# Gated linear attention rebuilt on 128-token blocks: log-decay tables, score mask, state recurrence and their on-chip buffers

A Trainium2 kernel in Tile, reviewed for correctness before it was run.

## The reference

~~~python
import math
import jax, jax.numpy as jnp
from jax import lax
import numpy as np
D_MODEL = 1024
BATCH = 1
SEQ = 1024
DEPTH = 2
MEM_LEN = 256
EPS = 1e-6
GLA_HEADS = 4
GLA_DV = 96
GLA_DK = 48
GLA_QK = GLA_HEADS * GLA_DK
GLA_WIDTH = GLA_HEADS * GLA_DV
GLA_GATE_RANK = 16
GLA_TAU = 16.0
GLA_CHUNK = 64
CONV_WIDTH = 256
CONV_K = 3
MLA_HEADS = 6
MLA_NOPE = 64
MLA_ROPE = 32
MLA_V = 64
MLA_Q_RANK = 256
MLA_KV_RANK = 256
MLA_WIDTH = MLA_HEADS * MLA_V
ROPE_BASE = 10000.0
Q_BLOCK = 128
D_MIX = GLA_WIDTH + CONV_WIDTH + MLA_WIDTH
MEM_HEADS = 4
MEM_HEAD_DIM = 128
MEM_INNER = MEM_HEADS * MEM_HEAD_DIM
IN_SPLITS = (GLA_QK, GLA_QK, GLA_WIDTH, GLA_GATE_RANK, GLA_WIDTH,
             CONV_WIDTH, CONV_WIDTH, CONV_WIDTH, CONV_WIDTH,
             MLA_Q_RANK, MLA_KV_RANK, MLA_ROPE, MLA_WIDTH)
IN_WIDTH = sum(IN_SPLITS)
kernel_name = 'hybrid_gla_shortconv_mla_memory_trunk'
def _split_points():
    pts, acc = [], 0
    for s in IN_SPLITS[:-1]:
        acc += s
        pts.append(acc)
    return pts
def rms_norm(x, g):
    xf = x.astype(jnp.float32)
    y = xf * lax.rsqrt(jnp.mean(xf * xf, axis=-1, keepdims=True) + EPS)
    return (y * g.astype(jnp.float32)).astype(x.dtype)
def rope_tables(positions):
    inv_freq = 1.0 / (ROPE_BASE ** (jnp.arange(0, MLA_ROPE, 2, dtype=jnp.float32) / MLA_ROPE))
    ang = positions.astype(jnp.float32)[..., None] * inv_freq
    return jnp.cos(ang), jnp.sin(ang)
def apply_rope(x, cos, sin):
    half = MLA_ROPE // 2
    xf = x.astype(jnp.float32)
    x1, x2 = xf[..., :half], xf[..., half:]
    c, s = cos[:, :, None, :], sin[:, :, None, :]
    return jnp.concatenate([x1 * c - x2 * s, x2 * c + x1 * s], axis=-1).astype(x.dtype)
def gla_chunked(q, k, v, log_a):
    B, S, H, dk = q.shape
    dv = v.shape[-1]
    C = GLA_CHUNK
    N = S // C
    def chunks(t):
        return t.astype(jnp.float32).reshape(B, N, C, H, t.shape[-1]).transpose(0, 3, 1, 2, 4)
    qf = chunks(q) * (dk ** -0.5)
    kf, vf, la = chunks(k), chunks(v), chunks(log_a)
    b = jnp.cumsum(la, axis=3)
    b_last = b[:, :, :, -1:, :]
    q_dec = qf * jnp.exp(b)
    k_inv = kf * jnp.exp(-b)
    k_end = kf * jnp.exp(b_last - b)
    mask = jnp.tril(jnp.ones((C, C), dtype=bool))
    A = jnp.einsum('bhncd,bhnjd->bhncj', q_dec, k_inv)
    A = jnp.where(mask, A, 0.0)
    o_intra = jnp.einsum('bhncj,bhnjv->bhncv', A, vf)
    U = jnp.einsum('bhncd,bhncv->bhndv', k_end, vf)
    decay = jnp.exp(b_last[:, :, :, 0, :])
    def step(state, inp):
        u, d = inp
        return d[..., None] * state + u, state
    init = jnp.zeros((B, H, dk, dv), jnp.float32)
    _, s_prev = lax.scan(step, init, (U.transpose(2, 0, 1, 3, 4), decay.transpose(2, 0, 1, 3)))
    s_prev = s_prev.transpose(1, 2, 0, 3, 4)
    o_inter = jnp.einsum('bhncd,bhndv->bhncv', q_dec, s_prev)
    o = o_intra + o_inter
    return o.transpose(0, 2, 3, 1, 4).reshape(B, S, H, dv)
def causal_attention_blocks(q, k, v, scale):
    B, S, H, D = q.shape
    Dv = v.shape[-1]
    nb = S // Q_BLOCK
    qb = q.reshape(B, nb, Q_BLOCK, H, D).transpose(1, 0, 2, 3, 4)
    key_pos = jnp.arange(S)
    def one_block(args):
        qblk, start = args
        s = jnp.einsum('bqhd,bkhd->bhqk', qblk, k).astype(jnp.float32) * scale
        qpos = start + jnp.arange(Q_BLOCK)
        allowed = key_pos[None, :] <= qpos[:, None]
        s = jnp.where(allowed, s, -1e30)
        p = jax.nn.softmax(s, axis=-1).astype(v.dtype)
        return jnp.einsum('bhqk,bkhd->bqhd', p, v)
    out = lax.map(one_block, (qb, jnp.arange(nb) * Q_BLOCK))
    return out.transpose(1, 0, 2, 3, 4).reshape(B, S, H, Dv)
def hybrid_mixer(xn, cos, sin, w_in, gla_w_gate, gla_b_gate, gla_norm, conv_w,
                 mla_q_norm, mla_w_uq, mla_kv_norm, mla_w_ukv, w_out):
    B, S, _ = xn.shape
    proj = xn @ w_in
    (gq, gk, gv, glr, ggate, cc, cb, ch, cgate,
     cq, ckv, kr, mgate) = jnp.split(proj, _split_points(), axis=-1)
    z = glr @ gla_w_gate + gla_b_gate
    log_a = (jax.nn.log_sigmoid(z.astype(jnp.float32)) / GLA_TAU).reshape(B, S, GLA_HEADS, GLA_DK)
    o_gla = gla_chunked(gq.reshape(B, S, GLA_HEADS, GLA_DK),
                        gk.reshape(B, S, GLA_HEADS, GLA_DK),
                        gv.reshape(B, S, GLA_HEADS, GLA_DV), log_a)
    o_gla = rms_norm(o_gla, gla_norm).astype(xn.dtype).reshape(B, S, GLA_WIDTH)
    o_gla = o_gla * jax.nn.silu(ggate)
    u = cc * ch
    conv = lax.conv_general_dilated(u, conv_w[:, None, :].astype(u.dtype), window_strides=(1,),
                                    padding=[(CONV_K - 1, 0)],
                                    dimension_numbers=('NWC', 'WIO', 'NWC'),
                                    feature_group_count=CONV_WIDTH)
    o_conv = cb * conv * jax.nn.silu(cgate)
    qh = (rms_norm(cq, mla_q_norm) @ mla_w_uq).reshape(B, S, MLA_HEADS, MLA_NOPE + MLA_ROPE)
    q_full = jnp.concatenate([qh[..., :MLA_NOPE], apply_rope(qh[..., MLA_NOPE:], cos, sin)], axis=-1)
    kvh = (rms_norm(ckv, mla_kv_norm) @ mla_w_ukv).reshape(B, S, MLA_HEADS, MLA_NOPE + MLA_V)
    k_rope = apply_rope(kr.reshape(B, S, 1, MLA_ROPE), cos, sin)
    k_full = jnp.concatenate([kvh[..., :MLA_NOPE],
                              jnp.broadcast_to(k_rope, (B, S, MLA_HEADS, MLA_ROPE))], axis=-1)
    v_mla = kvh[..., MLA_NOPE:]
    o_mla = causal_attention_blocks(q_full, k_full, v_mla, 1.0 / math.sqrt(MLA_NOPE + MLA_ROPE))
    o_mla = o_mla.reshape(B, S, MLA_WIDTH) * jax.nn.silu(mgate)
    return jnp.concatenate([o_gla, o_conv, o_mla], axis=-1) @ w_out
def memory_cross_attention(hn, mem, norm_mem, wq, wk, wv, wo):
    B, S, _ = hn.shape
    M = mem.shape[1]
    memn = rms_norm(mem, norm_mem)
    q = (hn @ wq).reshape(B, S, MEM_HEADS, MEM_HEAD_DIM)
    k = (memn @ wk).reshape(B, M, MEM_HEADS, MEM_HEAD_DIM)
    v = (memn @ wv).reshape(B, M, MEM_HEADS, MEM_HEAD_DIM)
    s = jnp.einsum('bshd,bmhd->bhsm', q, k).astype(jnp.float32) / math.sqrt(MEM_HEAD_DIM)
    p = jax.nn.softmax(s, axis=-1).astype(v.dtype)
    o = jnp.einsum('bhsm,bmhd->bshd', p, v).reshape(B, S, MEM_INNER)
    return o @ wo
def setup_inputs(seed: int = 0) -> dict:
    key = jax.random.key(seed)
    ks = jax.random.split(key, 24)
    f32 = jnp.float32
    def dense(k, fan_in, fan_out):
        return jax.random.normal(k, (DEPTH, fan_in, fan_out), f32) * (fan_in ** -0.5)
    def gain(k, n):
        return 1.0 + 0.02 * jax.random.normal(k, (DEPTH, n), f32)
    x = jax.random.normal(ks[0], (BATCH, SEQ, D_MODEL), f32)
    mem = jax.random.normal(ks[1], (BATCH, MEM_LEN, D_MODEL), f32)
    offset = jax.random.randint(ks[2], (BATCH, 1), 0, 1024, dtype=jnp.int32)
    positions = jnp.arange(SEQ, dtype=jnp.int32)[None, :] + offset
    return {
        'x': x,
        'mem': mem,
        'positions': positions,
        'norm_mix': gain(ks[3], D_MODEL),
        'w_in': dense(ks[4], D_MODEL, IN_WIDTH),
        'gla_w_gate': dense(ks[5], GLA_GATE_RANK, GLA_QK),
        'gla_b_gate': 0.02 * jax.random.normal(ks[6], (DEPTH, GLA_QK), f32),
        'gla_norm': gain(ks[7], GLA_DV),
        'conv_w': jax.random.normal(ks[8], (DEPTH, CONV_K, CONV_WIDTH), f32) * (CONV_K ** -0.5),
        'mla_q_norm': gain(ks[9], MLA_Q_RANK),
        'mla_w_uq': dense(ks[10], MLA_Q_RANK, MLA_HEADS * (MLA_NOPE + MLA_ROPE)),
        'mla_kv_norm': gain(ks[11], MLA_KV_RANK),
        'mla_w_ukv': dense(ks[12], MLA_KV_RANK, MLA_HEADS * (MLA_NOPE + MLA_V)),
        'w_out': dense(ks[13], D_MIX, D_MODEL),
        'norm_xattn': gain(ks[14], D_MODEL),
        'norm_mem': gain(ks[15], D_MODEL),
        'mem_wq': dense(ks[16], D_MODEL, MEM_INNER),
        'mem_wk': dense(ks[17], D_MODEL, MEM_INNER),
        'mem_wv': dense(ks[18], D_MODEL, MEM_INNER),
        'mem_wo': dense(ks[19], MEM_INNER, D_MODEL),
        'norm_final': 1.0 + 0.02 * jax.random.normal(ks[20], (D_MODEL,), f32),
    }
def reference(x, mem, positions, norm_mix, w_in, gla_w_gate, gla_b_gate, gla_norm, conv_w,
              mla_q_norm, mla_w_uq, mla_kv_norm, mla_w_ukv, w_out, norm_xattn, norm_mem,
              mem_wq, mem_wk, mem_wv, mem_wo, norm_final):
    cos, sin = rope_tables(positions)
    h = x
    for l in range(DEPTH):
        h = h + hybrid_mixer(rms_norm(h, norm_mix[l]), cos, sin, w_in[l], gla_w_gate[l],
                             gla_b_gate[l], gla_norm[l], conv_w[l], mla_q_norm[l], mla_w_uq[l],
                             mla_kv_norm[l], mla_w_ukv[l], w_out[l])
        h = h + memory_cross_attention(rms_norm(h, norm_xattn[l]), mem, norm_mem[l],
                                       mem_wq[l], mem_wk[l], mem_wv[l], mem_wo[l])
    return rms_norm(h, norm_final)
_drawn_inputs = setup_inputs
def setup_inputs(seed=0):
    import zlib
    import numpy as np
    out = dict(_drawn_inputs(seed))
    spreads = {}
    factors = {'gla_b_gate': 8.0,
     'gla_norm': 5.538,
     'mla_q_norm': 8.0,
     'mla_kv_norm': 8.0,
     'norm_xattn': 8.0,
     'norm_mem': 8.0,
     'norm_final': 2.95}
    for name, (base, spread) in spreads.items():
        noise = np.random.default_rng([zlib.crc32(name.encode()), seed]).standard_normal(out[name].shape)
        drawn = base * np.exp(spread * noise) if base else spread * noise
        out[name] = __import__('jax').numpy.asarray(drawn.astype(out[name].dtype))
    for name, factor in factors.items():
        out[name] = (out[name] * factor).astype(out[name].dtype)
    return out
~~~

## The kernel before

This version passed the check below.

Parts that the change does not touch are left out, as marked.

~~~python
import math
from contextlib import ExitStack
import numpy as np
import concourse.bass as bass
import concourse.tile as tile
from concourse import mybir
from concourse._compat import with_exitstack
F32 = mybir.dt.float32
F32R = mybir.dt.float32r
I32 = mybir.dt.int32
U32 = mybir.dt.uint32
AF = mybir.ActivationFunctionType
ALU = mybir.AluOpType
AX = mybir.AxisListType
P = 128
D = 1024
S = 1024
NT = S // P
KT = D // P
DEPTH = 2
MEM = 256
EPS = 1e-6
DK = 48
DV = 96
CH = 64
NCHUNK = S // CH
TAU = 16.0
HEADS = 6
MHEADS = 4
SCALE = 1.0 / math.sqrt(96)
XSCALE = 1.0 / math.sqrt(128)
NWIN = 25
NEG = -1e30
def weave(*gens):
    live = [[g, n, 0.0] for g, n in gens]
    while live:
        for item in list(live):
            item[2] += item[1]
            while item[2] >= 1.0:
                item[2] -= 1.0
                try:
                    next(item[0])
                except StopIteration:
                    live.remove(item)
                    break
def chain(*gens):
    for g in gens:
        yield from g
def run(g):
    for _ in g:
        pass
BUFS = {"s": 64, "p": 9, "pt": 4, "tq": 1}
BANKS = {"mm": 1, "S": 4, "t": 2, "v": 1}
PAIR = {
    "q1": ("t", "mm"), "k1": ("v", "S"), "gv": ("S", "v"), "gg": ("S", "v"), "mg": ("mm", "t"),
    "conv0": ("mm", "S"), "conv1": ("S", "t"), "lat0": ("mm", "S"), "lat1": ("v", "t"),
    "op": ("S", "t"), "xo": ("t", "S"), "xq0": ("S", "t"), "xq": ("mm", "S"), "mk": ("mm", "t"),
    "mv": ("mm", "S"), "fin": ("v", "t"),
}
ON_VECTOR = {
# ... lines 61 to 63 left out
class Trunk:
    def __init__(self, ctx, tc, A, depth=DEPTH, dbg=None):
# ... lines 66 to 70 left out
        self.cp = ctx.enter_context(tc.tile_pool(name="cp", bufs=1))
        self.sp = ctx.enter_context(tc.tile_pool(name="sp", bufs=1))
        self.wp = ctx.enter_context(tc.tile_pool(name="wp", bufs=1))
        self.mp = ctx.enter_context(tc.tile_pool(name="mp", bufs=1))
        self.dp = ctx.enter_context(tc.tile_pool(name="dp", bufs=1, space=bass.MemoryType.DRAM))
        self.pp = ctx.enter_context(tc.tile_pool(name="pp", bufs=1, space=bass.MemoryType.PSUM))
    def g(self, name, dtype=F32, tag="s", shape=None):
        return self.sp.tile(shape or [P, 512], dtype, tag=tag, bufs=BUFS[tag], name=name)
# ... lines 79 to 82 left out
    def psum(self, tag, name, shape=None):
        return self.pp.tile(shape or [P, 512], F32, tag=tag, bufs=BANKS[tag], name=name)
    def small(self, name, n=4):
        return self.mp.tile([P, n], F32, tag="small", bufs=16, name=name)
    def wraw(self, ap, shape, name):
        raw = self.wp.tile(shape, F32, tag="wr", bufs=2, name=name + "_r")
        self.nc.sync.dma_start(raw, ap)
        return raw
    def wsplit(self, raw, shape, name, eng=None, pin=False):
        hi = self.wp.tile(shape, F32R, tag="w", bufs=6, name=name + "_h")
        lo = self.wp.tile(shape, F32R, tag="w", bufs=6, name=name + "_l")
# ... lines 94 to 98 left out
        for a in range(0, n, step):
            b = slice(a, a + step)
            self.sub(eng or self.nc.gpsimd, lo[:, b], raw[:, b], hi[:, b])
        return hi, lo
# ... lines 103 to 107 left out
    def pick(self, what, n):
        return self.nc.vector if n % 4 in ON_VECTOR[what] else self.nc.gpsimd
    def sub(self, eng, lo, src, hi):
        eng.tensor_tensor(lo, src, hi.bitcast(F32), op=ALU.subtract)
    def mul(self, eng, out, a, b):
        eng.tensor_tensor(out, a, b, op=ALU.mult)
    def split(self, hi, lo, src, g=None, eng=None):
        nc = self.nc
        eng = eng or nc.vector
        if g is None:
            nc.scalar.copy(hi, src)
            self.sub(eng, lo, src, hi)
        else:
            nc.scalar.activation(hi, src, AF.Copy, scale=g)
            nc.vector.scalar_tensor_tensor(lo, src, g, hi.bitcast(F32), op0=ALU.mult, op1=ALU.subtract)
    def setup(self):
        nc, A, cp = self.nc, self.A, self.cp
        nc.scalar.preload_act_table_set("natural_log_exp_and_others")
        self.ident = cp.tile([P, P], F32, name="ident")
        nc.sync.dma_start(self.ident, A["c_ident"])
        one = self.g("one", tag="pt", shape=[P, P])
        nc.vector.memset(one, 1.0)
        self.ones = cp.tile([P, P], F32R, name="ones")
        nc.vector.tensor_copy(self.ones, one)
        self.eps = cp.tile([P, 1], F32, name="eps")
        nc.vector.memset(self.eps, EPS)
        self.gains = cp.tile([P, A["gains"].shape[1]], F32, name="gains")
        nc.sync.dma_start(self.gains, A["gains"])
    def setup2(self):
        nc, A, cp = self.nc, self.A, self.cp
        self.tri = cp.tile([P, P], F32, name="tri")
        nc.sync.dma_start(self.tri, A["c_tri"])
        self.gmask = cp.tile([P, P], F32, name="gmask")
        nc.sync.dma_start(self.gmask, A["c_gmask"])
        self.cmask = cp.tile([P, 256], F32, name="cmask")
        nc.sync.dma_start(self.cmask, A["c_cmask"])
        dup = self.g("dupr", tag="pt", shape=[P, P])
        nc.sync.dma_start(dup, A["c_dup"])
        self.dup = cp.tile([P, P], F32R, name="dup")
        nc.vector.tensor_copy(self.dup, dup)
        self.atb = []
        for i in range(2):
            a = cp.tile([P, 2 * P], F32, name=f"atb{i}")
            nc.gpsimd.memset(a, 0.0)
            self.atb.append(a)
        self.atn = 0
    def gain(self, l, what, i=0):
        off = GOFF[(l, what)] + i
        return self.gains[:, off : off + 1]
    def rope_args(self):
        nc, A, cp = self.nc, self.A, self.cp
        self.te = cp.tile([P, S], F32, name="te")
        self.to = cp.tile([P, S], F32, name="to")
        posi = self.g("posi", I32, "p")
        for c in range(2):
            nc.sync.dma_start(
                posi[64 * c : 64 * c + 64], A["positions"][:, c * 512 : c * 512 + 512].broadcast_to([64, 512])
            )
        e = nc.vector
        ang = self.g("ang", tag="p")
        nc.vector.tensor_copy(ang, posi)
        o = GOFF["rope"]
        invf, ca, cb, cc = (self.gains[:, o + i : o + i + 1] for i in range(4))
        e.tensor_scalar(ang, ang, invf, 1.0, op0=ALU.mult, op1=ALU.mult)
        n = self.g("ropen", tag="p")
        magic = 1.5 * 2.0**23
        for inv, pieces in RED:
            e.tensor_scalar(n, ang, inv, magic, op0=ALU.mult, op1=ALU.add)
            e.tensor_scalar(n, n, -magic, 1.0, op0=ALU.add, op1=ALU.mult)
            for c in pieces:
                e.scalar_tensor_tensor(ang, n, -c, ang, op0=ALU.mult, op1=ALU.add)
        nc.scalar.activation(n, ang, AF.Abs)
        e.tensor_scalar(ang, ang, cb, cc, op0=ALU.mult, op1=ALU.add)
        e.scalar_tensor_tensor(ang, n, ca, ang, op0=ALU.mult, op1=ALU.add)
        pi = float(np.float32(math.pi))
        if pi > math.pi:
            pi = float(np.nextafter(np.float32(pi), np.float32(0)))
        e.tensor_scalar(ang, ang, pi, -pi, op0=ALU.min, op1=ALU.max)
        e.memset(self.te[0:64], 1.0)
        e.memset(self.to[64:128], 1.0)
        self.ang = ang
    def rope_tables(self):
        nc = self.nc
        for c in range(2):
            cs = slice(c * 512, c * 512 + 512)
            src = self.ang[64 * c : 64 * c + 64]
            nc.scalar.activation(self.te[64:128, cs], src, AF.Sin)
            nc.scalar.activation(self.to[0:64, cs], src, AF.Sin)
        ins = nc.scalar.preload_act_table_set("natural_log_exp_and_others")
        self.tc.keep_in_program_order(ins)
    def rstd_half(self, acc, out, n, name, scale=None, tag="mm"):
        nc = self.nc
        ps = self.psum(tag, f"{name}_ms")
        hi, lo = self.g(f"{name}_ah", F32R, "pt"), self.g(f"{name}_al", F32R, "pt")
        self.split(hi, lo, acc)
        nc.tensor.matmul(ps, self.ones, hi, start=True, stop=False)
        nc.tensor.matmul(ps, self.ones, lo, start=False, stop=True)
        nc.scalar.activation(out, ps, AF.Ln, scale=1.0 / n, bias=self.eps)
        nc.scalar.activation(out, out, AF.Exp, scale=-0.5)
        if scale is not None:
            nc.vector.tensor_scalar(out, out, scale, None, op0=ALU.mult)
    def begin_stream(self, l, what):
        self.xn = []
        self.acc = None
        self.norm_of = (l, what)
    def absorb(self, m, ht, c, name, src=None, acc_eng=None, tag="pt"):
        nc = self.nc
        l, what = self.norm_of
        if c == 0:
            self.xn.append(([None, None], [None, None]))
            if m == 0:
                self.acc = self.g2(f"{name}_acc", tag="p")
        for i, n in enumerate("hl"):
            self.xn[m][i][c] = self.g(f"{name}_x{m}_{n}{c}", F32R)
        xh, xl = self.xn[m]
        s = ht if src is None else src
        self.split(xh[c], xl[c], s, self.gain(l, what, m))
        if m == 0:
            nc.scalar.activation(self.acc[c], s, AF.Square)
        else:
            sq = self.g(f"{name}_sq{m}_{c}", tag=tag)
            nc.scalar.activation(sq, s, AF.Square)
            (acc_eng or self.pick("acc", m)).tensor_tensor(
                self.acc[c], self.acc[c], sq, op=ALU.add
            )
        nc.sync.dma_start(self.hd[m][c], ht)
    def mm3(self, ps, a, b, first, last, **k):
        nc = self.nc
        nc.tensor.matmul(ps, a[0], b[0], start=first, stop=False, **k)
        nc.tensor.matmul(ps, a[0], b[1], start=False, stop=False, **k)
        nc.tensor.matmul(ps, a[1], b[0], start=False, stop=last, **k)
    def proj(self, ps, w, xs, c):
        n = len(xs)
# ... lines 241 to 243 left out
    def prelude(self):
        nc, A = self.nc, self.A
        self.hd = [[self.dp.tile([P, 512], F32, name=f"hd{m}_{c}") for c in range(2)] for m in range(KT)]
        xt = [None] * NT
        def load(c, f):
            for t in range(4 * c, 4 * c + 4):
                if f == 0:
                    xt[t] = [None, None]
                xt[t][f] = self.g(f"x{t}_{f}")
                nc.sync.dma_start(xt[t][f], A["x"][t * P : (t + 1) * P, f * 512 : f * 512 + 512])
        shape = [P, KT, P]
        def first(i):
            return self.wraw(A["w_in"][0, i].rearrange("p (k c) -> p k c", k=KT), shape, f"win0_{i}")
        def split(i):
            hi, lo = self.wsplit(raws[i], shape, f"win0_{i}", pin=True)
            self.first.append(lambda k: (hi[:, k, :], lo[:, k, :]))
        self.first = []
        raws = []
        for i in range(3):
            load(*divmod(i, 2))
            raws.append(first(i))
        load(1, 1)
        self.begin_stream(0, "mix")
        late = []
        for c in range(2):
            for m in range(KT):
                ps = self.psum("t", f"xt{m}_{c}")
                for j in range(4):
                    src = xt[c * 4 + j][m // 4]
                    nc.tensor.transpose(
                        ps[:, j * P : (j + 1) * P], src[:, (m % 4) * P : (m % 4 + 1) * P], self.ident
                    )
                ht = self.g(f"h0_{m}_{c}")
                nc.vector.tensor_copy(ht, ps)
                late.append((m, ht, c))
                while len(late) > 3:
                    self.absorb(*late.pop(0), "h0", acc_eng=nc.gpsimd, tag="s")
                if c == 0 and m in (1, 5, 7):
                    split(len(self.first))
        while late:
            self.absorb(*late.pop(0), "h0", acc_eng=nc.gpsimd, tag="s")
    def mem_prelude(self):
        nc, A = self.nc, self.A
        self.memd = [self.dp.tile([P, 2, MEM], F32, name=f"memd{g}") for g in range(4)]
        ms = []
        for t in range(2):
            s = self.g2(f"mem{t}")
            r = self.small(f"memr{t}", 2)
            for f in range(2):
                nc.sync.dma_start(s[f], A["mem"][t * P : (t + 1) * P, f * 512 : f * 512 + 512])
                sq = self.g(f"memsq{t}_{f}", tag="pt")
                nc.scalar.activation(sq, s[f], AF.Square, accum_out=r[:, f : f + 1])
            nc.vector.tensor_tensor(r[:, 0:1], r[:, 0:1], r[:, 1:2], op=ALU.add)
            nc.scalar.activation(r[:, 0:1], r[:, 0:1], AF.Ln, scale=1.0 / D, bias=self.eps)
            nc.scalar.activation(r[:, 0:1], r[:, 0:1], AF.Exp, scale=-0.5)
            for f in range(2):
                nc.vector.tensor_scalar(s[f], s[f], r[:, 0:1], None, op0=ALU.mult)
            ms.append(s)
            yield
        for g in range(4):
            ps = self.psum("t", f"memt_{g}")
            for j in range(2):
                k = 2 * g + j
                for t in range(2):
                    nc.tensor.transpose(
                        ps[:, j * MEM + t * P : j * MEM + (t + 1) * P],
                        ms[t][k // 4][:, (k % 4) * P : (k % 4 + 1) * P], self.ident,
                    )
            mt = self.g(f"memT{g}", tag="pt")
            nc.vector.tensor_copy(mt, ps)
            nc.sync.dma_start(self.memd[g].rearrange("p k c -> p (k c)"), mt)
            yield
    def win(self, l, i, name, dst, tags=("mm", "S")):
        if l == 0 and i < 3:
            w = self.first[i]
        else:
            w = self.wtile(self.A["w_in"][l, i], f"win{l}_{i}", eng=self.pick("win", i))
        for c in range(2):
            ps = self.psum(tags[c], f"{name}_ps{c}")
            self.proj(ps, w, self.x1, c)
            self.nc.vector.tensor_tensor(dst(c), ps, self.R[c], op=ALU.mult)
            yield
    def silu(self, g, name):
        nc = self.nc
        tmp = self.g(name, tag="pt")
        nc.scalar.activation(tmp, g, AF.Exp, scale=-1.0)
        nc.vector.tensor_scalar(tmp, tmp, 1.0, 1.0, op0=ALU.add, op1=ALU.mult)
        for a in range(0, 512, 128):
            nc.vector.reciprocal(tmp[:, a : a + 128], tmp[:, a : a + 128])
        self.mul(nc.gpsimd, g, g, tmp)
    def gate(self, l, i, dram, name):
        gs = []
        def dst(c):
            gs.append(self.g(f"{name}_{c}", tag="pt"))
            return gs[-1]
        n = 0
        for _ in self.win(l, i, name, dst, PAIR[name[:2]]):
            self.silu(gs[n], f"{name}s_{n}")
            self.nc.sync.dma_start(dram[n], gs[n])
            n += 1
            yield
    def in_q(self, l, p, tags=("mm", "S")):
        self.gq[p] = self.g2(f"gq{l}_{p}")
        yield from self.win(l, 5 * p, f"gq{l}_{p}", lambda c: self.gq[p][c], tags)
    def in_k(self, l, p, tags=("mm", "S")):
        self.gk[p] = self.g2(f"gk{l}_{p}")
        yield from self.win(l, 5 * p + 1, f"gk{l}_{p}", lambda c: self.gk[p][c], tags)
    def in_v(self, l, f, tags=("mm", "S")):
        self.vf[f] = self.g2(f"vf{l}_{f}")
        yield from self.win(l, 2 + f, f"gv{l}_{f}", lambda c: self.vf[f][c], tags)
    def v_tokens(self, l):
        nc = self.nc
        for t in range(NT):
            ps = self.psum("t", f"gvt{l}_{t}")
            for f in range(3):
                nc.tensor.transpose(
                    ps[:, f * P : (f + 1) * P], self.vf[f][t // 4][:, (t % 4) * P : (t % 4 + 1) * P], self.ident
                )
            self.gv[t] = self.g(f"gv{l}_{t}", shape=[P, 384])
            nc.scalar.copy(self.gv[t], ps[:, :384])
            if t % 2 == 1:
                yield
    def gla_front(self, l, p):
        nc = self.nc
        bias = self.gain(l, "gbias", p)
        dec = self.mp.tile([P, NCHUNK], F32, tag="dec", bufs=2, name=f"dec{l}_{p}")
        self.dec[p] = dec
        q0 = self.gq[p]
        q1 = self.g2(f"gq1_{l}_{p}")
        for c in range(2):
            a = self.g(f"gla_a{l}_{p}_{c}", tag="p")
            b = self.g(f"gla_b{l}_{p}_{c}", tag="p")
            ps = self.psum("t", f"z{l}_{p}_{c}")
            nc.tensor.matmul(ps, self.wg[:, p, :], self.glr[c][0:80], start=True, stop=True)
            nc.scalar.activation(a, ps, AF.Abs, bias=bias)
            nc.vector.tensor_scalar(b, ps, bias, 0.0, op0=ALU.add, op1=ALU.min)
            nc.scalar.activation(a, a, AF.Exp, scale=-1.0)
            nc.scalar.activation(a, a, AF.Ln, bias=1.0)
            nc.gpsimd.tensor_tensor(b, b, a, op=ALU.subtract)
            for j in (0, 256):
                js = slice(j, j + 256)
                nc.vector.tensor_tensor_scan(a[:, js], self.cmask, b[:, js], 0.0, op0=ALU.mult, op1=ALU.add)
            yield
            nc.scalar.activation(b, a, AF.Exp, scale=1.0 / TAU)
            nc.scalar.activation(a, a, AF.Exp, scale=-1.0 / TAU)
            nc.vector.tensor_copy(dec[:, 8 * c : 8 * c + 8], b.rearrange("p (n c) -> p n c", c=CH)[:, :, CH - 1])
            for qd, hs in ((q1, slice(64, 128)), (q0, slice(0, 64))):
                nc.vector.scalar_tensor_tensor(
                    qd[c][hs], q0[c][hs], self.gain(l, "gqs", p)[hs], b[hs], op0=ALU.mult, op1=ALU.mult
                )
            nc.gpsimd.memset(q1[c][0:64], 0.0)
            nc.gpsimd.memset(q0[c][64:128], 0.0)
            self.mul(nc.gpsimd, self.gk[p][c], self.gk[p][c], a)
            yield
        self.gq[p] = (q0, q1)
    def gla_start(self, l):
        nc = self.nc
        self.dec = [None, None]
        raw = self.g(f"wgr{l}", tag="pt", shape=[80, 2, P])
        nc.sync.dma_start(raw, self.A["w_gate"][l])
        self.wg = self.g(f"wg{l}", F32R, shape=[80, 2, P])
        nc.scalar.copy(self.wg, raw)
        self.sub(nc.vector, self.wg[64:80], raw[64:80], self.wg[64:80])
        self.glr = self.g2(f"glr{l}", F32R)
        for c in range(2):
            z, q = self.glr[c], self.gq[0][c]
            nc.scalar.copy(z[0:80], q[0:80])
            self.sub(nc.vector, z[32:48], q[0:16], z[0:16])
            nc.scalar.copy(z[64:80], q[0:16])
        self.kr = self.g2(f"kr{l}")
        for c in range(2):
            for dst, (q, r) in enumerate(((0, 64), (1, 0), (1, 0), (0, 64))):
                nc.sync.dma_start(self.kr[c][dst * 16 : dst * 16 + 16], self.gq[q][c][r : r + 16])
    def gla_body(self, l, p):
        nc = self.nc
        q, k, dec = self.gq[p], self.gk[p], self.dec[p]
        Q = None
        st = None
        for t in range(NT):
            c = t // 4
            ts = slice((t % 4) * P, (t % 4 + 1) * P)
            if t % 4 == 0:
                ps = self.psum("t", f"kTps{l}_{p}_{t}")
                for j in range(4):
                    nc.tensor.transpose(ps[:, j * P : (j + 1) * P], k[c][:, j * P : (j + 1) * P], self.ident)
                kT = self.g(f"kT{l}_{p}_{t}", shape=[P, 4, P])
                nc.scalar.copy(kT, ps.rearrange("p (j c) -> p j c", j=4))
            gv = self.gv[t]
            at = self.psum("S", f"at{l}_{p}_{t}")
            for h in range(2):
                for n in range(2):
                    cs = slice(ts.start + 64 * n, ts.start + 64 * n + 64)
                    nc.tensor.matmul(
                        at[64 * n : 64 * n + 64, h * 64 : h * 64 + 64], k[c][:, cs], q[h][c][:, cs],
                        start=True, stop=True,
                    )
            ab = self.atb[self.atn % 2]
            self.atn += 1
            for n in range(2):
                ns = slice(64 * n, 64 * n + 64)
                nc.vector.copy_predicated(
                    ab[ns].rearrange("p (h c) -> p h c", h=2)[:, :, ns],
                    self.gmask[ns, ns].bitcast(U32).rearrange("p (o c) -> p o c", o=1).broadcast_to([64, 2, 64]),
                    at[ns, :P].rearrange("p (h c) -> p h c", h=2),
                )
            if t % 2 == 0:
                ups = [self.psum("S", f"up{l}_{p}_{t}_{n}") for n in range(2)]
                for n in range(2):
                    ns = slice(64 * n, 64 * n + 64)
                    for j in range(2):
                        for h in range(2):
                            nc.tensor.matmul(
                                ups[n][64 * h : 64 * h + 64, j * DV : (j + 1) * DV],
                                kT[ns, t % 4 + j, 64 * h : 64 * h + 64],
                                self.gv[t + j][ns, (2 * p + h) * DV : (2 * p + h + 1) * DV],
                                start=True, stop=True,
                            )
                osb = self.g(f"osb{l}_{p}_{t}", tag="p", shape=[P, 2, 192])
            states = []
            for n in range(2):
                states.append(st)
                ci = 2 * t + n
                if ci == NCHUNK - 1:
                    break
                u = ups[n][:, (t % 2) * DV : (t % 2 + 1) * DV]
                Qn = self.mp.tile([P, DV], F32, tag="Q", bufs=3, name=f"Q{l}_{p}_{ci}")
                if Q is None:
                    nc.vector.tensor_copy(Qn, u)
                else:
                    nc.vector.scalar_tensor_tensor(Qn, Q, dec[:, ci - 1 : ci], u, op0=ALU.mult, op1=ALU.add)
                Q = Qn
                st = self.mp.tile([P, DV], F32, tag="st", bufs=5, name=f"st{l}_{p}_{ci}")
                nc.scalar.activation(st, Q, AF.Copy, scale=dec[:, ci : ci + 1])
            o = self.psum("v", f"o{l}_{p}_{t}")
            for h in range(2):
                oc = slice(h * DV, (h + 1) * DV)
                nc.tensor.matmul(
                    o[:, oc], ab[:, h * P : (h + 1) * P], gv[:, (2 * p + h) * DV : (2 * p + h + 1) * DV],
                    start=True, stop=False, skip_group_check=True,
                )
                for n in range(2):
                    if states[n] is None:
                        continue
                    nc.tensor.matmul(
                        o[64 * n : 64 * n + 64, oc],
                        q[h][c][:, (t % 4) * P + 64 * n : (t % 4) * P + 64 * n + 64], states[n],
                        start=False, stop=True, skip_group_check=True,
                    )
            nc.scalar.copy(osb[:, t % 2, :], o[:, 0:192])
            if t % 2 == 1:
                sq = self.g(f"osq{l}_{p}_{t}", tag="p", shape=[P, 2, 192])
                self.mul(nc.gpsimd, sq, osb, osb)
                ms = self.small(f"oms{l}_{p}_{t}", 4)
                nc.vector.tensor_reduce(ms, sq.rearrange("p t (h d) -> p (t h) d", d=DV), axis=AX.X, op=ALU.add)
                nc.scalar.activation(ms, ms, AF.Ln, scale=1.0 / DV, bias=self.eps)
                nc.scalar.activation(ms, ms, AF.Exp, scale=-0.5)
                for j in range(2):
                    tt = t - 1 + j
                    ov = self.gv[tt][:, 192 * p : 192 * p + 192]
                    nc.vector.tensor_tensor(
                        ov.rearrange("p (h d) -> p h d", d=DV), osb[:, j].rearrange("p (h d) -> p h d", d=DV),
                        ms[:, 2 * j : 2 * j + 2].rearrange("p (a o) -> p a o", o=1).broadcast_to([P, 2, DV]),
                        op=ALU.mult,
                    )
                    nc.sync.dma_start(self.god[tt][:, 192 * p : 192 * p + 192], ov)
                yield
    def gla_mix(self, l):
        nc = self.nc
        for j in range(2):
            hi, lo = self.parts(f"mix{l}_{3 + j}")
            for c in range(2):
                self.split(hi[c], lo[c], self.cy[j][c], eng=self.pick("conv", 2 * j + c))
            self.mix[3 + j] = (hi, lo)
            yield
        for c in range(2):
            go = []
            for j in range(4):
                go.append(self.g(f"go{l}_{c}_{j}", shape=[P, 384]))
                nc.sync.dma_start(go[j], self.god[4 * c + j])
            for f in range(3):
                if c == 0:
                    self.mix[f] = self.parts(f"mix{l}_{f}")
                hi, lo = self.mix[f]
                gt = self.g(f"ggl{l}_{f}_{c}", tag="p")
                nc.sync.dma_start(gt, self.ggd[f][c])
                ps = self.psum("t", f"gmps{l}_{f}_{c}")
                for j in range(4):
                    nc.tensor.transpose(ps[:, j * P : (j + 1) * P], go[j][:, f * P : (f + 1) * P], self.ident)
                nc.vector.scalar_tensor_tensor(gt, ps, self.gain(l, "gnorm", f), gt, op0=ALU.mult, op1=ALU.mult)
                self.split(hi[c], lo[c], gt, eng=self.pick("gla", f + c))
                yield
    def conv(self, l, j):
# ... lines 536 to 543 left out
        def dst(name):
            def f(c):
                tmp[c] = self.g(f"{name}{l}_{j}_{c}", tag="pt")
                return tmp[c]
            return f
        w = [self.gain(l, "conv", 2 * k + j) for k in range(3)]
        c = 0
        for _ in self.win(l, base + 1, f"ch{l}_{j}", dst("ch"), tags):
            self.mul(nc.gpsimd, u[c], u[c], tmp[c])
            nc.scalar.activation(y[c], u[c], AF.Copy, scale=w[2])
            for s in (1, 2):
                nc.vector.scalar_tensor_tensor(
                    y[c][:, s:], u[c][:, : 512 - s], w[2 - s], y[c][:, s:], op0=ALU.mult, op1=ALU.add
                )
                if c == 1:
                    nc.vector.scalar_tensor_tensor(
                        y[1][:, :s], u[0][:, 512 - s :], w[2 - s], y[1][:, :s], op0=ALU.mult, op1=ALU.add
                    )
            c += 1
# ... lines 563 to 574 left out
    def latent(self, l, what, base):
        nc = self.nc
        raw = [self.g2(f"{what}{l}_{i}") for i in range(2)]
        acc = self.g2(f"{what}acc{l}", tag="pt")
        for i in range(2):
            c = 0
            for _ in self.win(l, base + i, f"{what}{l}_{i}", lambda c: raw[i][c], PAIR[f"lat{i}"]):
                if i == 0:
                    nc.scalar.activation(acc[c], raw[i][c], AF.Square)
                else:
                    sq = self.g(f"{what}sq{l}_{c}", tag="pt")
                    nc.scalar.activation(sq, raw[i][c], AF.Square)
                    nc.vector.tensor_tensor(acc[c], acc[c], sq, op=ALU.add)
                c += 1
                yield
        parts = [self.parts(f"{what}p{l}_{i}") for i in range(2)]
        setattr(self, what, parts)
        for c in range(2):
            self.rstd_half(acc[c], acc[c], 256, f"{what}{l}_{c}", tag="S")
            for i in range(2):
                hi, lo = parts[i]
                nc.vector.tensor_tensor(raw[i][c], raw[i][c], acc[c], op=ALU.mult)
                self.split(hi[c], lo[c], raw[i][c], self.gain(l, what, i))
        yield
    def krope(self, l):
        nc = self.nc
        for c in range(2):
            kr = self.kr[c]
            cs = slice(c * 512, c * 512 + 512)
            nc.vector.tensor_tensor(kr[0:64], kr[0:64], self.to[0:64, cs], op=ALU.mult)
            ps = self.psum("t", f"yps{l}_{c}")
            parts = self.g(f"krp{l}_{c}", F32R, "pt")
            nc.scalar.copy(parts[0:64], kr[0:64])
            self.sub(nc.vector, parts[64:128], kr[0:64], parts[0:64])
# ... lines 609 to 706 left out
    def mla_tail(self, l, h, ip):
# ... lines 708 to 746 left out
        if hh == 0:
            self.tq = self.mp.tile([P, 256], F32, tag="avt", bufs=2, name=f"avt{l}_{p}_{ip}")
# ... lines 749 to 1000 left out
    def dram(self, name, n, shape):
        return [self.dp.tile(shape, F32, name=f"{name}{i}") for i in range(n)]
# ... lines 1003 to 1081 left out
@with_exitstack
def tile_trunk(ctx: ExitStack, tc: tile.TileContext, A, out, depth=DEPTH, dbg=None):
    Trunk(ctx, tc, A, depth, dbg).go(out)
def _gain_layout():
# ... lines 1086 to 1096 left out
GOFF, NGAIN = _gain_layout()
# ... lines 1098 to 1114 left out
RED = _reduction()
def _columns():
    o = {}
    acc = 0
    for name, n in (
        ("gq", 192), ("gk", 192), ("gv", 384), ("glr", 16), ("ggate", 384), ("cc", 256), ("cb", 256),
        ("ch", 256), ("cgate", 256), ("cq", 256), ("ckv", 256), ("kr", 32), ("mgate", 384),
    ):
# ... lines 1123 to 1127 left out
    for p in range(2):
        for w in ("gq", "gk"):
            cols = []
            for h in (2 * p, 2 * p + 1):
                cols += slots.get((w, h), z16) + o[w][h * DK : (h + 1) * DK]
            tiles.append(cols)
        if p == 0:
            tiles += [o["gv"][j * P : (j + 1) * P] for j in range(3)]
    tiles += [o["ggate"][j * P : (j + 1) * P] for j in range(3)]
    for j in range(2):
        for w in ("cc", "ch", "cb", "cgate"):
            tiles.append(o[w][j * P : (j + 1) * P])
    for w in ("cq", "ckv", "mgate"):
        for j in range(len(o[w]) // P):
            tiles.append(o[w][j * P : (j + 1) * P])
    return tiles
def _take(w, cols):
# ... lines 1145 to 1151 left out
def layout(i):
# ... lines 1153 to 1162 left out
    for l in range(DEPTH):
        q = []
        for h in range(HEADS):
            c = list(range(h * 96, h * 96 + 96))
            nope, x1, x2 = c[:64], c[64:80], c[80:96]
            q += nope + x1 + x2 + x2 + x1 if h % 2 == 0 else x1 + x2 + x2 + x1 + nope
        kn = [h * 128 + d for h in range(HEADS) for d in range(64)]
        v = [h * 128 + 64 + d for h in range(HEADS) for d in range(64)]
        lat.append(
            np.stack([_ktile(uq[l][:, q[:384]]), _ktile(uq[l][:, q[384:]]), _ktile(ukv[l][:, kn]), _ktile(ukv[l][:, v])])
        )
# ... lines 1174 to 1177 left out
    for l in range(DEPTH):
# ... lines 1179 to 1182 left out
        if l < DEPTH - 1:
            for m in range(0, KT, 2):
                b.append(np.concatenate([_ktile(w[:, (m + j) * P : (m + j + 1) * P]) for j in range(2)], axis=1))
        else:
            for nh in range(2):
                for g in range(2):
                    b.append(_ktile(w[g * 256 : (g + 1) * 256, nh * 512 : (nh + 1) * 512]))
        mem.append(np.stack(b))
    a["w_mem"] = np.stack(mem)
    wg = f("gla_w_gate")
# ... lines 1193 to 1199 left out
    a["w_gate"] = gp
    g = np.zeros((P, NGAIN), np.float32)
    qs = np.zeros((P, 2), np.float32)
    for r in (16, 80):
        qs[r : r + DK] = np.float32(DK**-0.5)
    for l in range(DEPTH):
        def put(what, cols):
# ... lines 1207 to 1211 left out
        put("cq", f("mla_q_norm")[l].reshape(2, P).T)
        put("ckv", f("mla_kv_norm")[l].reshape(2, P).T)
        put("conv", f("conv_w")[l].reshape(6, P).T)
        put("gbias", gb[l].T)
        put("gqs", qs)
        put("gnorm", np.concatenate([f("gla_norm")[l]] * 4).reshape(3, P).T)
    inv = (1.0 / (np.float32(10000.0) ** (np.arange(0, 32, 2, dtype=np.float32) / np.float32(32)))).astype(np.float32)
    ro = GOFF["rope"]
    for base in (0, 64):
        for r in range(64):
            p = base + r
            g[p, ro] = inv[r % 16]
            if r < 32:
                g[p, ro + 1 : ro + 4] = (-1.0, 0.0, np.float32(math.pi / 2))
            else:
                g[p, ro + 1 : ro + 4] = (0.0, -1.0 if r < 48 else 1.0, 0.0)
    a["gains"] = g
    a["x"] = f("x")[0]
    a["mem"] = f("mem")[0]
    a["positions"] = f("positions")
    a["norm_final"] = f("norm_final").reshape(1, D)
    a["c_ident"] = np.eye(P, dtype=np.float32)
    t = np.arange(P)
    a["c_tri"] = np.where(t[None, :] <= t[:, None], 0.0, NEG).astype(np.float32)
    same = (t[:, None] // CH == t[None, :] // CH) & (t[:, None] <= t[None, :])
    a["c_gmask"] = same.astype(np.float32)
    cm = np.ones((P, 256), np.float32)
    cm[:, ::CH] = 0.0
    a["c_cmask"] = cm
    dup = np.zeros((P, P), np.float32)
    for r in range(64):
        dup[r, r % 32 :: 32] = 1.0
        dup[64 + r, r % 32 :: 32] = 1.0
    a["c_dup"] = dup
    return {n: np.ascontiguousarray(v) for n, v in a.items()}
def kernel(**inputs):
    import concourse.bacc as bacc
    from concourse.bass_utils import run_bass_kernel_spmd
    nc = bacc.Bacc("TRN2", target_bir_lowering=False, num_devices=1)
    arrays, A = {}, {}
    for name, v in layout(inputs).items():
        arrays[f"in_{name}"] = v
        A[name] = nc.dram_tensor(f"in_{name}", v.shape, mybir.dt.from_np(v.dtype), kind="ExternalInput").ap()
    out = nc.dram_tensor("out_0", (S, D), F32, kind="ExternalOutput").ap()
    with tile.TileContext(nc, schedule_with_timeline_sim=True) as tc:
        tile_trunk(tc, A, out)
    r = run_bass_kernel_spmd(nc, [arrays], core_ids=[0])
    return r.results[0]["out_0"].reshape(1, S, D)
~~~

## The change

The change processes the gated linear attention in blocks of 128 tokens instead of chunks of 64, while keeping the exponents as small as a 64-token cumulative sum gives. Each block measures its decay from its midpoint: the first half's running sums have the half's total subtracted, and the state carried between blocks is decayed from one midpoint to the next. Scores, state updates and state reads then become full 128-row matmuls covering both heads of a pair, which roughly halves the serial recurrence steps. To pay for the wider state tiles, the scan mask is stored in bfloat16 and two buffer counts are lowered.

~~~diff
--- before.py
+++ after.py
@@ -22,9 +22,8 @@
 EPS = 1e-6
 DK = 48
 DV = 96
 CH = 64
-NCHUNK = S // CH
 TAU = 16.0
 HEADS = 6
 MHEADS = 4
 SCALE = 1.0 / math.sqrt(96)
@@ -138,10 +137,12 @@
         self.tri = cp.tile([P, P], F32, name="tri")
         nc.sync.dma_start(self.tri, A["c_tri"])
         self.gmask = cp.tile([P, P], F32, name="gmask")
         nc.sync.dma_start(self.gmask, A["c_gmask"])
-        self.cmask = cp.tile([P, 256], F32, name="cmask")
-        nc.sync.dma_start(self.cmask, A["c_cmask"])
+        cm = self.g("cmaskr", tag="pt", shape=[P, 256])
+        nc.sync.dma_start(cm, A["c_cmask"])
+        self.cmask = cp.tile([P, 256], mybir.dt.bfloat16, name="cmask")
+        nc.vector.tensor_copy(self.cmask, cm)
         dup = self.g("dupr", tag="pt", shape=[P, P])
         nc.sync.dma_start(dup, A["c_dup"])
         self.dup = cp.tile([P, P], F32R, name="dup")
         nc.vector.tensor_copy(self.dup, dup)
@@ -365,9 +366,10 @@
                 yield
     def gla_front(self, l, p):
         nc = self.nc
         bias = self.gain(l, "gbias", p)
-        dec = self.mp.tile([P, NCHUNK], F32, tag="dec", bufs=2, name=f"dec{l}_{p}")
+        tot = self.mp.tile([P, 2 * NT], F32, tag="tot", bufs=2, name=f"tot{l}_{p}")
+        dec = self.mp.tile([P, NT], F32, tag="dec", bufs=2, name=f"dec{l}_{p}")
         self.dec[p] = dec
         q0 = self.gq[p]
         q1 = self.g2(f"gq1_{l}_{p}")
         for c in range(2):
@@ -382,20 +384,31 @@
             nc.gpsimd.tensor_tensor(b, b, a, op=ALU.subtract)
             for j in (0, 256):
                 js = slice(j, j + 256)
                 nc.vector.tensor_tensor_scan(a[:, js], self.cmask, b[:, js], 0.0, op0=ALU.mult, op1=ALU.add)
+            tc8 = tot[:, 8 * c : 8 * c + 8]
+            nc.vector.tensor_copy(tc8, a.rearrange("p (n c) -> p n c", c=CH)[:, :, CH - 1])
+            first = a.rearrange("p (t n c) -> p t n c", n=2, c=CH)[:, :, 0]
+            nc.vector.tensor_tensor(
+                first, first, tc8.rearrange("p (t n) -> p t n", n=2)[:, :, 0:1].broadcast_to([P, 4, CH]),
+                op=ALU.subtract,
+            )
             yield
             nc.scalar.activation(b, a, AF.Exp, scale=1.0 / TAU)
             nc.scalar.activation(a, a, AF.Exp, scale=-1.0 / TAU)
-            nc.vector.tensor_copy(dec[:, 8 * c : 8 * c + 8], b.rearrange("p (n c) -> p n c", c=CH)[:, :, CH - 1])
             for qd, hs in ((q1, slice(64, 128)), (q0, slice(0, 64))):
                 nc.vector.scalar_tensor_tensor(
                     qd[c][hs], q0[c][hs], self.gain(l, "gqs", p)[hs], b[hs], op0=ALU.mult, op1=ALU.mult
                 )
             nc.gpsimd.memset(q1[c][0:64], 0.0)
             nc.gpsimd.memset(q0[c][64:128], 0.0)
             self.mul(nc.gpsimd, self.gk[p][c], self.gk[p][c], a)
             yield
+        n = NT - 1
+        ends = tot[:, 1 : 2 * n + 1].rearrange("p (t n) -> p t n", n=2)[:, :, 0]
+        starts = tot[:, 2 : 2 * n + 2].rearrange("p (t n) -> p t n", n=2)[:, :, 0]
+        nc.vector.tensor_tensor(dec[:, 0:n], ends, starts, op=ALU.add)
+        nc.scalar.activation(dec[:, 0:n], dec[:, 0:n], AF.Exp, scale=1.0 / TAU)
         self.gq[p] = (q0, q1)
     def gla_start(self, l):
         nc = self.nc
         self.dec = [None, None]
@@ -428,68 +441,44 @@
                     nc.tensor.transpose(ps[:, j * P : (j + 1) * P], k[c][:, j * P : (j + 1) * P], self.ident)
                 kT = self.g(f"kT{l}_{p}_{t}", shape=[P, 4, P])
                 nc.scalar.copy(kT, ps.rearrange("p (j c) -> p j c", j=4))
             gv = self.gv[t]
+            pair = slice(2 * p * DV, 2 * (p + 1) * DV)
             at = self.psum("S", f"at{l}_{p}_{t}")
             for h in range(2):
-                for n in range(2):
-                    cs = slice(ts.start + 64 * n, ts.start + 64 * n + 64)
-                    nc.tensor.matmul(
-                        at[64 * n : 64 * n + 64, h * 64 : h * 64 + 64], k[c][:, cs], q[h][c][:, cs],
-                        start=True, stop=True,
-                    )
+                nc.tensor.matmul(at[:, h * P : (h + 1) * P], k[c][:, ts], q[h][c][:, ts], start=True, stop=True)
             ab = self.atb[self.atn % 2]
             self.atn += 1
-            for n in range(2):
-                ns = slice(64 * n, 64 * n + 64)
-                nc.vector.copy_predicated(
-                    ab[ns].rearrange("p (h c) -> p h c", h=2)[:, :, ns],
-                    self.gmask[ns, ns].bitcast(U32).rearrange("p (o c) -> p o c", o=1).broadcast_to([64, 2, 64]),
-                    at[ns, :P].rearrange("p (h c) -> p h c", h=2),
-                )
+            nc.vector.copy_predicated(
+                ab.rearrange("p (h c) -> p h c", h=2),
+                self.gmask.bitcast(U32).rearrange("p (o c) -> p o c", o=1).broadcast_to([P, 2, P]),
+                at[:, : 2 * P].rearrange("p (h c) -> p h c", h=2),
+            )
             if t % 2 == 0:
-                ups = [self.psum("S", f"up{l}_{p}_{t}_{n}") for n in range(2)]
-                for n in range(2):
-                    ns = slice(64 * n, 64 * n + 64)
-                    for j in range(2):
-                        for h in range(2):
-                            nc.tensor.matmul(
-                                ups[n][64 * h : 64 * h + 64, j * DV : (j + 1) * DV],
-                                kT[ns, t % 4 + j, 64 * h : 64 * h + 64],
-                                self.gv[t + j][ns, (2 * p + h) * DV : (2 * p + h + 1) * DV],
-                                start=True, stop=True,
-                            )
                 osb = self.g(f"osb{l}_{p}_{t}", tag="p", shape=[P, 2, 192])
-            states = []
-            for n in range(2):
-                states.append(st)
-                ci = 2 * t + n
-                if ci == NCHUNK - 1:
-                    break
-                u = ups[n][:, (t % 2) * DV : (t % 2 + 1) * DV]
-                Qn = self.mp.tile([P, DV], F32, tag="Q", bufs=3, name=f"Q{l}_{p}_{ci}")
-                if Q is None:
-                    nc.vector.tensor_copy(Qn, u)
-                else:
-                    nc.vector.scalar_tensor_tensor(Qn, Q, dec[:, ci - 1 : ci], u, op0=ALU.mult, op1=ALU.add)
-                Q = Qn
-                st = self.mp.tile([P, DV], F32, tag="st", bufs=5, name=f"st{l}_{p}_{ci}")
-                nc.scalar.activation(st, Q, AF.Copy, scale=dec[:, ci : ci + 1])
             o = self.psum("v", f"o{l}_{p}_{t}")
             for h in range(2):
                 oc = slice(h * DV, (h + 1) * DV)
                 nc.tensor.matmul(
                     o[:, oc], ab[:, h * P : (h + 1) * P], gv[:, (2 * p + h) * DV : (2 * p + h + 1) * DV],
-                    start=True, stop=False, skip_group_check=True,
+                    start=True, stop=st is None, skip_group_check=True,
                 )
-                for n in range(2):
-                    if states[n] is None:
-                        continue
+                if st is not None:
                     nc.tensor.matmul(
-                        o[64 * n : 64 * n + 64, oc],
-                        q[h][c][:, (t % 4) * P + 64 * n : (t % 4) * P + 64 * n + 64], states[n],
-                        start=False, stop=True, skip_group_check=True,
+                        o[:, oc], q[h][c][:, ts], st[:, oc], start=False, stop=True, skip_group_check=True,
                     )
+            if t < NT - 1:
+                u = self.psum("S", f"up{l}_{p}_{t}")
+                nc.tensor.matmul(u[:, 0:192], kT[:, t % 4, :], gv[:, pair], start=True, stop=True)
+                if Q is None:
+                    Q = self.mp.tile([P, 192], F32, tag="Q", bufs=2, name=f"Q{l}_{p}")
+                    nc.vector.tensor_copy(Q, u[:, 0:192])
+                else:
+                    nc.vector.scalar_tensor_tensor(
+                        Q, Q, dec[:, t - 1 : t], u[:, 0:192], op0=ALU.mult, op1=ALU.add
+                    )
+                st = self.mp.tile([P, 192], F32, tag="st", bufs=3, name=f"st{l}_{p}_{t}")
+                nc.scalar.activation(st, Q, AF.Copy, scale=dec[:, t : t + 1])
             nc.scalar.copy(osb[:, t % 2, :], o[:, 0:192])
             if t % 2 == 1:
                 sq = self.g(f"osq{l}_{p}_{t}", tag="p", shape=[P, 2, 192])
                 self.mul(nc.gpsimd, sq, osb, osb)
@@ -1232,10 +1221,9 @@
     a["norm_final"] = f("norm_final").reshape(1, D)
     a["c_ident"] = np.eye(P, dtype=np.float32)
     t = np.arange(P)
     a["c_tri"] = np.where(t[None, :] <= t[:, None], 0.0, NEG).astype(np.float32)
-    same = (t[:, None] // CH == t[None, :] // CH) & (t[:, None] <= t[None, :])
-    a["c_gmask"] = same.astype(np.float32)
+    a["c_gmask"] = (t[:, None] <= t[None, :]).astype(np.float32)
     cm = np.ones((P, 256), np.float32)
     cm[:, ::CH] = 0.0
     a["c_cmask"] = cm
     dup = np.zeros((P, P), np.float32)
~~~

## The check

The check is the build for the chip, then a run in the instruction-level simulator with its race detector on. The run must end, and the outputs must be finite and agree with the reference within bounds. The ways it can end:

A. it passes
B. a data race: two accesses to the same memory (SBUF, PSUM or DRAM) that nothing orders, a PSUM bank conflict among them
C. a semaphore race: a wait that different increments can meet, or an increment or clear that is not ordered with a wait and can change what the wait sees
D. deadlock or hang: instructions wait on each other for ever, whether the build finds the cycle, the simulator stops, or the run times out
E. NaN or inf turns up in an output or on the way
F. wrong values: finite, but they differ from the reference by more than the check allows
G. a read of memory that was never written or still holds another tile's data, or an access out of bounds
H. the build refuses the kernel: no space, an operand or instruction that the hardware rules do not allow, or a check of the builder such as low-precision accumulation
I. the chip stops the program with an error

## The review, before the run

**Decay algebra.** The scan still resets every 64 columns. `tc8` captures each half's total before `first` is rewritten in place, both on VectorE in program order.
- With midpoint m, the first half holds b_i − m and the second half holds the sum from m. So q·exp(b') times k·exp(−b') gives exp(b_i − b_j) for every pair in the block.
- With `n = 7`, `ends` selects `tot` columns 1,3,…,13 and `starts` selects 2,4,…,14. Hence `dec[t] = exp((tot[2t+1] + tot[2t+2])/TAU)`, the step from midpoint t to midpoint t+1.
- `Q` uses `dec[t-1]` and `st` uses `dec[t]`, with t at most 6. Column 7 of `dec` is never written and never read.

**Range.** Gate logits are of order 1, so 64 log-sigmoids sum to about −52, or about −3.2 after `TAU`. Factors stay near exp(±3.2), and masked-out scores near exp(6.4). The subtraction loses only fp32 rounding on about 50, then divided by 16.

**Scores and mask.** `at[j, i]` contracts all 128 rows. `q0` is zero in rows 64–127 and `q1` in rows 0–63, so each head sees its own keys. The new `c_gmask` is j ≤ i over the whole block, matching that orientation. `atb` is zeroed once and the mask never varies, so unwritten positions stay zero.

**State matmul.** `u[:, 0:192]` also computes the two cross-head blocks. They are finite, and the zero halves of `q[h]` remove them when `st[:, oc]` is read. Slot rows 0–15 and 64–79 are zero in q through `gqs`. All 192 columns of `u`, `Q` and `st` are written before use.

**PSUM.** In `o`, head 0's group ends before head 1's `start=True`, so the bank-wide clearing of written bits described on the Trainium skill's PSUM page destroys no open sum. At t = 0, `stop=st is None` closes the group on the single matmul. `at` and `u` are each consumed within their own trip, so the four `S` banks carry less than when `ups` lived across two trips. `o` is drained to `osb` in the same trip.

**Buffer reuse.** `Q` is updated in place; Tile orders each update after the ScalarE read that produced `st`.
- One `Q` per (l, p) with two slots allows both pairs to be live.
- `st` has three slots. If the two bodies are woven at their odd-t yields, the order is A0 A1 B0 B1 A2 A3 B2.
- B1 can take A0's slot, A2 can take A1's, and B2 can take B1's. Each is released by an `o` matmul earlier in program order, so there is no cycle.
- `gv[t]` is overwritten by normalised output only after both `o` and `u` have read it.
- `cmaskr` is one more short-lived `pt` tile, released by its copy.

**Shapes.** `first` is [P, 4, 64], and the broadcast of `tc8` matches it. `pair` is 192 columns inside 384. `kT[:, t % 4, :]` matches the current 512-column half.

**SBUF space.** This deserves the least trust.
- `Q` goes from 1152 to 1536 bytes per partition and `st` from 1920 to 2304. `dec` plus `tot` goes from 128 to 192. `cmask` falls from 1024 to 512. The net is +320.
- The visible pools before the change come to about 212,450 bytes, assuming a 2 KiB `tq` tile and about 350 bytes of gains.
- The Trainium skill's SBUF page gives about 208 KiB usable. Almost nothing would remain.
- Tiles in omitted code could consume that, but the mask's move to bfloat16 looks sized to this margin.

**Mixed dtypes.** `tensor_tensor_scan` now takes a bfloat16 mask with fp32 data and an fp32 output. The skill's VectorE page says compute is fp32 internally, and 0 and 1 are exact in bfloat16. The accumulating output is still fp32, so a low-precision check has no reason to fire.

**Removed name.** `NCHUNK` has no remaining use in the visible code.

Chances: A 82%, B 1%, C 1%, D 2%, E 1%, F 3%, G 1%, H 8%, I 1%.

Forecast: A

## The result

The version passed the check. It also gave the right result on a Trainium2 chip.

## An earlier try

An earlier version of this change deadlocked:

~~~text
DeadlockException: Deadlock detected!
Tile Q0_1_1_1264 (needed by I-1265, InstTensorScalarPtr from kernel.py::464) is waiting for a slot of tag 'Q' of pool 'mp' (bufs=2); all of that tag's slots are held by Q0_0_1_1137, Q0_1_0_1250.
Tile o0_1_2_1496 (needed by I-1497, InstMatmult from kernel.py::473) is waiting for a slot of tag 'v' of pool 'pp' (bufs=1); all of that tag's slots are held by o0_0_3_1390.
Tile at0_1_3_1502 (needed by I-1503, InstMatmult from kernel.py::446) is waiting for a slot of tag 'S' of pool 'pp' (bufs=4); all of that tag's slots are held by up0_0_2_1368, up0_0_3_1384, up0_1_1_1262, up0_1_2_1490.
Tile win0_10_h_1908 (needed by I-1910, InstTensorCopy from kernel.py::93) is waiting for a slot of tag 'w' of pool 'wp' (bufs=6); all of that tag's slots are held by win0_7_h_1530, win0_7_l_1531, win0_8_h_1659, win0_8_l_1660, win0_9_h_1788, win0_9_l_1789.
Tile win0_13_r_2073 (needed by I-2074, InstDMACopy from kernel.py::88) is waiting for a slot of tag 'wr' of pool 'wp' (bufs=2); all of that tag's slots are held by win0_10_r_1906, win0_11_r_2002.
If the tiles on a line above must be live at the same time, raise bufs= for their tag or give some of them another tag.
[cut]
~~~

From that version to this one:

~~~diff
--- before.py
+++ after.py
@@ -42,19 +42,19 @@
                 except StopIteration:
                     live.remove(item)
                     break
 def chain(*gens):
     for g in gens:
         yield from g
 def run(g):
     for _ in g:
         pass
-BUFS = {"s": 63, "p": 9, "pt": 4, "tq": 1}
+BUFS = {"s": 64, "p": 9, "pt": 4, "tq": 1}
 BANKS = {"mm": 1, "S": 4, "t": 2, "v": 1}
 PAIR = {
     "q1": ("t", "mm"), "k1": ("v", "S"), "gv": ("S", "v"), "gg": ("S", "v"), "mg": ("mm", "t"),
     "conv0": ("mm", "S"), "conv1": ("S", "t"), "lat0": ("mm", "S"), "lat1": ("v", "t"),
     "op": ("S", "t"), "xo": ("t", "S"), "xq0": ("S", "t"), "xq": ("mm", "S"), "mk": ("mm", "t"),
     "mv": ("mm", "S"), "fin": ("v", "t"),
 }
 ON_VECTOR = {
     "win": (3,), "acc": (0, 2), "conv": (0, 2), "gla": (1, 3), "q": (0,), "mla": (0, 2),
@@ -132,20 +132,22 @@
         nc.vector.memset(self.eps, EPS)
         self.gains = cp.tile([P, A["gains"].shape[1]], F32, name="gains")
         nc.sync.dma_start(self.gains, A["gains"])
     def setup2(self):
         nc, A, cp = self.nc, self.A, self.cp
         self.tri = cp.tile([P, P], F32, name="tri")
         nc.sync.dma_start(self.tri, A["c_tri"])
         self.gmask = cp.tile([P, P], F32, name="gmask")
         nc.sync.dma_start(self.gmask, A["c_gmask"])
-        self.cmask = cp.tile([P, 256], F32, name="cmask")
-        nc.sync.dma_start(self.cmask, A["c_cmask"])
+        cm = self.g("cmaskr", tag="pt", shape=[P, 256])
+        nc.sync.dma_start(cm, A["c_cmask"])
+        self.cmask = cp.tile([P, 256], mybir.dt.bfloat16, name="cmask")
+        nc.vector.tensor_copy(self.cmask, cm)
         dup = self.g("dupr", tag="pt", shape=[P, P])
         nc.sync.dma_start(dup, A["c_dup"])
         self.dup = cp.tile([P, P], F32R, name="dup")
         nc.vector.tensor_copy(self.dup, dup)
         self.atb = []
         for i in range(2):
             a = cp.tile([P, 2 * P], F32, name=f"atb{i}")
             nc.gpsimd.memset(a, 0.0)
             self.atb.append(a)
@@ -447,43 +449,41 @@
             ab = self.atb[self.atn % 2]
             self.atn += 1
             nc.vector.copy_predicated(
                 ab.rearrange("p (h c) -> p h c", h=2),
                 self.gmask.bitcast(U32).rearrange("p (o c) -> p o c", o=1).broadcast_to([P, 2, P]),
                 at[:, : 2 * P].rearrange("p (h c) -> p h c", h=2),
             )
             if t % 2 == 0:
                 osb = self.g(f"osb{l}_{p}_{t}", tag="p", shape=[P, 2, 192])
-            before = st
-            if t < NT - 1:
-                u = self.psum("S", f"up{l}_{p}_{t}")
-                nc.tensor.matmul(u[:, 0:192], kT[:, t % 4, :], gv[:, pair], start=True, stop=True)
-                Qn = self.mp.tile([P, 192], F32, tag="Q", bufs=2, name=f"Q{l}_{p}_{t}")
-                if Q is None:
-                    nc.vector.tensor_copy(Qn, u[:, 0:192])
-                else:
-                    nc.vector.scalar_tensor_tensor(
-                        Qn, Q, dec[:, t - 1 : t], u[:, 0:192], op0=ALU.mult, op1=ALU.add
-                    )
-                Q = Qn
-                st = self.mp.tile([P, 192], F32, tag="st", bufs=4, name=f"st{l}_{p}_{t}")
-                nc.scalar.activation(st, Q, AF.Copy, scale=dec[:, t : t + 1])
             o = self.psum("v", f"o{l}_{p}_{t}")
             for h in range(2):
                 oc = slice(h * DV, (h + 1) * DV)
                 nc.tensor.matmul(
                     o[:, oc], ab[:, h * P : (h + 1) * P], gv[:, (2 * p + h) * DV : (2 * p + h + 1) * DV],
-                    start=True, stop=before is None, skip_group_check=True,
+                    start=True, stop=st is None, skip_group_check=True,
                 )
-                if before is not None:
+                if st is not None:
                     nc.tensor.matmul(
-                        o[:, oc], q[h][c][:, ts], before[:, oc], start=False, stop=True, skip_group_check=True,
+                        o[:, oc], q[h][c][:, ts], st[:, oc], start=False, stop=True, skip_group_check=True,
                     )
+            if t < NT - 1:
+                u = self.psum("S", f"up{l}_{p}_{t}")
+                nc.tensor.matmul(u[:, 0:192], kT[:, t % 4, :], gv[:, pair], start=True, stop=True)
+                if Q is None:
+                    Q = self.mp.tile([P, 192], F32, tag="Q", bufs=2, name=f"Q{l}_{p}")
+                    nc.vector.tensor_copy(Q, u[:, 0:192])
+                else:
+                    nc.vector.scalar_tensor_tensor(
+                        Q, Q, dec[:, t - 1 : t], u[:, 0:192], op0=ALU.mult, op1=ALU.add
+                    )
+                st = self.mp.tile([P, 192], F32, tag="st", bufs=3, name=f"st{l}_{p}_{t}")
+                nc.scalar.activation(st, Q, AF.Copy, scale=dec[:, t : t + 1])
             nc.scalar.copy(osb[:, t % 2, :], o[:, 0:192])
             if t % 2 == 1:
                 sq = self.g(f"osq{l}_{p}_{t}", tag="p", shape=[P, 2, 192])
                 self.mul(nc.gpsimd, sq, osb, osb)
                 ms = self.small(f"oms{l}_{p}_{t}", 4)
                 nc.vector.tensor_reduce(ms, sq.rearrange("p t (h d) -> p (t h) d", d=DV), axis=AX.X, op=ALU.add)
                 nc.scalar.activation(ms, ms, AF.Ln, scale=1.0 / DV, bias=self.eps)
                 nc.scalar.activation(ms, ms, AF.Exp, scale=-0.5)
                 for j in range(2):
~~~

## Why

**State tiles.** The earlier try decides this place. It built a new `Qn` on every trip, named `Q{l}_{p}_{t}`, with `bufs=2`.
- The names and suffixes give the code order: `Q0_0_1_1137`, `Q0_1_0_1250`, `Q0_1_1_1264`, then `up0_0_2_1368`. Two trips of pair 0 come first, then two of pair 1, then pair 0 again.
- The waiter is `Q0_1_1`. Both holders come before it.
- `Q0_1_0` is an input of the very update that writes `Q0_1_1`, so it cannot be freed first.
- `Q0_0_1` still has a reader, pair 0's update at t = 2. That update writes `Q0_0_2`, whose first write comes after `Q0_1_1` in code order and needs a slot of the same tag.

Two live recurrences that each step from an old tile to a new one need three slots; there were two.

The lines for tags `v` and `S` follow from this. `o0_0_3` needs the state made from `Q0_0_2`, so it keeps the only `v` bank. The four `up` tiles wait for updates that cannot run.

The passing version creates one `Q` per `(l, p)` under `if Q is None:` and then writes `scalar_tensor_tensor(Q, Q, dec[:, t - 1 : t], ...)`. Two pairs now need exactly two slots. Tile orders each update after the ScalarE copy into `st` that reads the old value. Going back to a fresh tile at `bufs=2` would restore the cycle. A fresh 192-column tile at `bufs=3` was not run; the kernel before had a fresh `DV`-wide `Qn` at `bufs=3` and passed.

**`st` with three slots.** The matmuls into `o` now read `st` before the trip makes the next one. At each allocation the pair's old state already has its last reader earlier in the code. Only the other pair's state must stay live, so two slots are the minimum and three leave one spare. In the earlier order, with `before`, the old and new states overlapped in code order.

**Decay.** `tc8` is copied before `first` is overwritten, so `tot` keeps both half totals. Slices `1 : 2 * n + 1` and `2 : 2 * n + 2` with n = 7 pair the second half of block t with the first half of block t+1. That is the step between midpoints which the update (`dec[t-1]`) and `st` (`dec[t]`) both need. Copying after the subtraction would have stored a zero for each first half. Column 7 of `dec` is never written; the exponential over `dec[:, 0:n]` avoids it. A full-width one would read unwritten memory.

**`dec` is ready in time.** It is written just before `self.gq[p] = (q0, q1)`, the tuple that `gla_body` indexes.

**Scores.** The matmul spans 128 tokens, and `c_gmask` was widened to match. Keeping the old `same` term would have dropped every first-half key seen by a second-half query.

**Cross-head blocks.** `u` holds products of one head's keys with the other's values. The memsets of `q1[c][0:64]` and `q0[c][64:128]` cancel them when `st[:, oc]` is read.

**PSUM group.** Each head's pair of matmuls finishes before the next `start=True` in the same bank. Issuing both starts first would make head 0's second matmul overwrite its partial sum, by the bank-wide clearing on the Trainium skill's page "PSUM — Partial Sum Buffer".

**Not settled.** `Q` reuse, the reordering of `o` and `u`, the narrower mask, `st` going from four slots to three and `s` going from 63 to 64 changed together, so no run isolates them. No wait on tag `s` appears in the message, which is cut. Whether the kernel would still fit with an fp32 mask was not run.

## On a chip

The stated result settles values for one run on a Trainium2 chip, including the bfloat16 mask in `tensor_tensor_scan`. Neither result says how fast the kernel is: no timing is shown, and the in-place `Q` makes each VectorE update wait for the ScalarE read before it.

## The review in hindsight

The review was right. The deciding step was the slot count: "One `Q` per (l, p) with two slots allows both pairs to be live", together with the woven order "A0 A1 B0 B1 A2 A3 B2". The suffixes in the earlier try's message show that same order from A1 on, and the version that broke this count deadlocked with a wait on that tag first in the message. The walk through `st` holds too: every release it names is a read earlier in the code.

It also worked out the midpoint algebra with indices (`n = 7`, columns 1, 3, … and 2, 4, …) rather than trusting the slices, and saw that column 7 of `dec` stays unwritten and unread.

One small gap is real. It accepted the in-place update as safe without saying that it was required: with two slots, a fresh tile per trip needs three. Its largest doubt, SBUF space, rested on an estimate with almost nothing to spare. The pass shows that the kernel fits but does not confirm the margin.

## What to carry to other kernels

When tiles get wider and buffer counts are cut to pay for it, count the live tiles at each allocation in code order, across every generator woven together. A recurrence that writes a fresh tile while reading the old one needs two slots at its step and one while it waits, so two such chains on one tag need at least three; updating in place needs at least one each. Making the last read of the old tile independent of the new one, and of anything that waits for the new one's slot, lowers the count in the same way.
